# Forget-gate weights moved into shared front-phase slots, and the MoE overflow block given its own selection tiles and one weight staging tile

A Trainium2 kernel in Tile, reviewed for correctness before it was run.

## The reference

~~~python
import jax, jax.numpy as jnp
from jax import lax
import numpy as np
D_MODEL = 2048
BATCH = 1
SEQ = 256
DEPTH = 1
CHUNK = 128
SGU_GROUPS = 8
SGU_GROUP_DIM = D_MODEL // 16
SGU_WIDTH = SGU_GROUPS * SGU_GROUP_DIM
FOX_HEADS = 8
HEAD_DIM = 128
FOX_WIDTH = FOX_HEADS * HEAD_DIM
Q_BLOCK = 128
N_GROUPS = 4
EXPERTS_PER_GROUP = 8
N_EXPERTS = N_GROUPS * EXPERTS_PER_GROUP
TOP_K = 2
D_EXPERT = D_MODEL // 4
EXPERT_BLOCK = 128
EPS = 1e-6
OFF_U = 0
OFF_V = OFF_U + SGU_WIDTH
OFF_Q = OFF_V + SGU_WIDTH
OFF_K = OFF_Q + FOX_WIDTH
OFF_VA = OFF_K + FOX_WIDTH
OFF_F = OFF_VA + FOX_WIDTH
OFF_GATE = OFF_F + FOX_HEADS
IN_COLS = OFF_GATE + 2 * D_MODEL
kernel_name = 'hybrid_sgu_fox_hmoe_block'
def rms_norm(x, g):
    xf = x.astype(jnp.float32)
    y = xf * lax.rsqrt(jnp.mean(xf * xf, axis=-1, keepdims=True) + EPS)
    return (y * g.astype(jnp.float32)).astype(x.dtype)
def layer_norm(x, g, b):
    xf = x.astype(jnp.float32)
    mu = jnp.mean(xf, axis=-1, keepdims=True)
    var = jnp.mean(jnp.square(xf - mu), axis=-1, keepdims=True)
    y = (xf - mu) * lax.rsqrt(var + EPS)
    return (y * g.astype(jnp.float32) + b.astype(jnp.float32)).astype(x.dtype)
def chunked_sgu(u, v, ln_g, ln_b, w_s, b_s):
    B, S, _ = u.shape
    nc = S // CHUNK
    v = layer_norm(v, ln_g, ln_b)
    vg = v.reshape(B, nc, CHUNK, SGU_GROUPS, SGU_GROUP_DIM)
    causal = jnp.tril(jnp.ones((CHUNK, CHUNK), dtype=bool))
    w = jnp.where(causal[None], w_s, jnp.zeros_like(w_s))
    s = jnp.einsum('gts,bcsgd->bctgd', w, vg) + b_s.T[None, None, :, :, None]
    return u * s.reshape(B, S, SGU_WIDTH)
def forgetting_attention(q, k, v, f_logit, q_g, k_g):
    B, S, H, Dh = q.shape
    q = rms_norm(q, q_g)
    k = rms_norm(k, k_g)
    log_f = jax.nn.log_sigmoid(f_logit.astype(jnp.float32))
    c = jnp.cumsum(log_f, axis=1)
    c_k = c.transpose(0, 2, 1)
    nb = S // Q_BLOCK
    qb = q.reshape(B, nb, Q_BLOCK, H, Dh).transpose(1, 0, 2, 3, 4)
    cqb = c.reshape(B, nb, Q_BLOCK, H).transpose(1, 0, 3, 2)
    kpos = jnp.arange(S)
    scale = HEAD_DIM ** -0.5
    def block(args):
        qi, cqi, i = args
        s = jnp.einsum('bqhd,bkhd->bhqk', qi, k).astype(jnp.float32) * scale
        s = s + cqi[..., :, None] - c_k[:, :, None, :]
        qpos = i * Q_BLOCK + jnp.arange(Q_BLOCK)
        s = jnp.where(qpos[:, None] >= kpos[None, :], s, -jnp.inf)
        p = jax.nn.softmax(s, axis=-1)
        return jnp.einsum('bhqk,bkhd->bqhd', p.astype(v.dtype), v)
    o = lax.map(block, (qb, cqb, jnp.arange(nb)))
    return o.transpose(1, 0, 2, 3, 4).reshape(B, S, H * Dh)
def hierarchical_moe(h, w_rg, b_rg, w_re, b_re, w_g, w_u, w_d):
    B, S, D = h.shape
    T = B * S
    xt = h.reshape(T, D)
    g_logits = (xt @ w_rg + b_rg).astype(jnp.float32)
    g_prob = jax.nn.softmax(g_logits, axis=-1)
    grp = jnp.argmax(g_logits, axis=-1)
    p_grp = jnp.take_along_axis(g_prob, grp[:, None], axis=1)
    e_logits = (xt @ w_re + b_re).astype(jnp.float32).reshape(T, N_GROUPS, EXPERTS_PER_GROUP)
    e_logits = jnp.take_along_axis(e_logits, grp[:, None, None], axis=1)[:, 0]
    top_v, top_i = lax.top_k(e_logits, TOP_K)
    w_top = jax.nn.softmax(top_v, axis=-1) * p_grp
    eid = grp[:, None] * EXPERTS_PER_GROUP + top_i
    A = T * TOP_K
    eid_f = eid.reshape(A)
    tok_f = jnp.repeat(jnp.arange(T, dtype=jnp.int32), TOP_K)
    gate_f = w_top.reshape(A)
    order = jnp.argsort(eid_f)
    e_sorted = eid_f[order]
    counts = jnp.bincount(eid_f, length=N_EXPERTS)
    starts = jnp.cumsum(counts) - counts
    padded = ((counts + EXPERT_BLOCK - 1) // EXPERT_BLOCK) * EXPERT_BLOCK
    pad_ends = jnp.cumsum(padded)
    pad_starts = pad_ends - padded
    dest = pad_starts[e_sorted] + (jnp.arange(A) - starts[e_sorted])
    P = A + N_EXPERTS * EXPERT_BLOCK
    NB = P // EXPERT_BLOCK
    buf_tok = jnp.full((P,), T, dtype=jnp.int32).at[dest].set(tok_f[order])
    buf_gate = jnp.zeros((P,), jnp.float32).at[dest].set(gate_f[order])
    blk_e = jnp.minimum(jnp.searchsorted(pad_ends, jnp.arange(NB) * EXPERT_BLOCK, side='right'), N_EXPERTS - 1)
    x_pad = jnp.concatenate([xt, jnp.zeros((1, D), xt.dtype)], axis=0)
    xb = x_pad[buf_tok].reshape(NB, EXPERT_BLOCK, D)
    def expert_block(args):
        xi, e = args
        return (jax.nn.silu(xi @ w_g[e]) * (xi @ w_u[e])) @ w_d[e]
    yb = lax.map(expert_block, (xb, blk_e)).reshape(P, D)
    y = jnp.zeros((T + 1, D), jnp.float32).at[buf_tok].add(yb.astype(jnp.float32) * buf_gate[:, None])[:T]
    return y.astype(h.dtype).reshape(B, S, D)
def setup_inputs(seed: int = 0) -> dict:
    key = jax.random.key(seed)
    ks = jax.random.split(key, 24)
    f32 = jnp.float32
    nrm = lambda k, shape, s: jax.random.normal(k, shape, f32) * s
    L = DEPTH
    return {
        'x': jax.random.normal(ks[0], (BATCH, SEQ, D_MODEL), f32),
        'norm1_g': 1.0 + nrm(ks[1], (L, D_MODEL), 0.05),
        'w_in': nrm(ks[2], (L, D_MODEL, IN_COLS), D_MODEL ** -0.5),
        'b_gate': nrm(ks[3], (L, 2 * D_MODEL), 0.1),
        'b_forget': 2.0 + nrm(ks[4], (L, FOX_HEADS), 0.5),
        'sgu_ln_g': 1.0 + nrm(ks[5], (L, SGU_WIDTH), 0.05),
        'sgu_ln_b': nrm(ks[6], (L, SGU_WIDTH), 0.05),
        'w_spatial': nrm(ks[7], (L, SGU_GROUPS, CHUNK, CHUNK), CHUNK ** -0.5),
        'b_spatial': 1.0 + nrm(ks[8], (L, SGU_GROUPS, CHUNK), 0.1),
        'q_norm_g': 1.0 + nrm(ks[9], (L, HEAD_DIM), 0.05),
        'k_norm_g': 1.0 + nrm(ks[10], (L, HEAD_DIM), 0.05),
        'w_proj_sgu': nrm(ks[11], (L, SGU_WIDTH, D_MODEL), SGU_WIDTH ** -0.5),
        'w_proj_fox': nrm(ks[12], (L, FOX_WIDTH, D_MODEL), FOX_WIDTH ** -0.5),
        'w_out': nrm(ks[13], (L, D_MODEL, D_MODEL), D_MODEL ** -0.5),
        'norm2_g': 1.0 + nrm(ks[14], (L, D_MODEL), 0.05),
        'w_router_group': nrm(ks[15], (L, D_MODEL, N_GROUPS), D_MODEL ** -0.5),
        'b_router_group': nrm(ks[16], (L, N_GROUPS), 0.01),
        'w_router_expert': nrm(ks[17], (L, D_MODEL, N_EXPERTS), D_MODEL ** -0.5),
        'b_router_expert': nrm(ks[18], (L, N_EXPERTS), 0.01),
        'w_expert_gate': nrm(ks[19], (L, N_EXPERTS, D_MODEL, D_EXPERT), D_MODEL ** -0.5),
        'w_expert_up': nrm(ks[20], (L, N_EXPERTS, D_MODEL, D_EXPERT), D_MODEL ** -0.5),
        'w_expert_down': nrm(ks[21], (L, N_EXPERTS, D_EXPERT, D_MODEL), D_EXPERT ** -0.5),
    }
def reference(x, norm1_g, w_in, b_gate, b_forget, sgu_ln_g, sgu_ln_b, w_spatial, b_spatial,
              q_norm_g, k_norm_g, w_proj_sgu, w_proj_fox, w_out, norm2_g,
              w_router_group, b_router_group, w_router_expert, b_router_expert,
              w_expert_gate, w_expert_up, w_expert_down):
    B, S, D = x.shape
    for l in range(DEPTH):
        h = rms_norm(x, norm1_g[l])
        z = h @ w_in[l]
        u = jax.nn.gelu(z[..., OFF_U:OFF_V])
        v = jax.nn.gelu(z[..., OFF_V:OFF_Q])
        q = z[..., OFF_Q:OFF_K].reshape(B, S, FOX_HEADS, HEAD_DIM)
        k = z[..., OFF_K:OFF_VA].reshape(B, S, FOX_HEADS, HEAD_DIM)
        va = z[..., OFF_VA:OFF_F].reshape(B, S, FOX_HEADS, HEAD_DIM)
        f_logit = z[..., OFF_F:OFF_GATE] + b_forget[l]
        gates = jax.nn.sigmoid(z[..., OFF_GATE:] + b_gate[l])
        g_sgu = gates[..., :D]
        g_fox = gates[..., D:]
        y_sgu = chunked_sgu(u, v, sgu_ln_g[l], sgu_ln_b[l], w_spatial[l], b_spatial[l]) @ w_proj_sgu[l]
        y_fox = forgetting_attention(q, k, va, f_logit, q_norm_g[l], k_norm_g[l]) @ w_proj_fox[l]
        x = x + (g_sgu * y_sgu + g_fox * y_fox) @ w_out[l]
        h2 = rms_norm(x, norm2_g[l])
        x = x + hierarchical_moe(h2, w_router_group[l], b_router_group[l], w_router_expert[l],
                                 b_router_expert[l], w_expert_gate[l], w_expert_up[l], w_expert_down[l])
    return x
_drawn_inputs = setup_inputs
def setup_inputs(seed=0):
    import zlib
    import numpy as np
    out = dict(_drawn_inputs(seed))
    spreads = {}
    factors = {'sgu_ln_b': 3.322, 'b_router_group': 5.253, 'b_router_expert': 3.875, 'k_norm_g': 2.794}
    for name, (base, spread) in spreads.items():
        noise = np.random.default_rng([zlib.crc32(name.encode()), seed]).standard_normal(out[name].shape)
        drawn = base * np.exp(spread * noise) if base else spread * noise
        out[name] = __import__('jax').numpy.asarray(drawn.astype(out[name].dtype))
    for name, factor in factors.items():
        out[name] = (out[name] * factor).astype(out[name].dtype)
    return out
~~~

## The kernel before

This version deadlocked:

~~~text
DeadlockException: Deadlock detected!
Tile wo_6343 (needed by I-6236, BassTileConditionalBlock from kernel.py::496) is waiting for a slot of tag 'xT' of pool 'moe' (bufs=2); only 1 of that tag's slots is held (by xT_5822), but this control-flow block can't start until as many are free as its body uses.
Tile ew_6576 (needed by I-6577, InstDMACopy from kernel.py::327) is waiting for a slot of tag 'ew' (without tag= or offset=, a tile's tag is its name) of pool 'ra' (bufs=2); all of that tag's slots are held by ew_5872, ew_6033.
Tile ew_6580 (needed by I-6581, InstDMACopy from kernel.py::327) is waiting for a slot of tag 'ew' (without tag= or offset=, a tile's tag is its name) of pool 'rb' (bufs=2); all of that tag's slots are held by ew_6035, ew_6037.
If the tiles on a line above must be live at the same time, raise bufs= for their tag or give some of them another tag.
  line 657, in kernel: with tile.TileContext(nc) as tc:
~~~

~~~python
from contextlib import ExitStack
import concourse.bass as bass
import concourse.tile as tile
from concourse import mybir
from concourse._compat import with_exitstack
from concourse.masks import make_identity
F32 = mybir.dt.float32
F32R = mybir.dt.float32r
BF16 = mybir.dt.bfloat16
I32 = mybir.dt.int32
AF = mybir.ActivationFunctionType
ALU = mybir.AluOpType
AX = mybir.AxisListType
P = 128
S = 256
D = 2048
NT = 2
KT = 16
SW = 1024
NH = 8
NG = 4
EPG = 8
NE = NG * EPG
DE = 512
CAP = 32
EPS = 1e-6
OVER_AT = 1
NEG = -1.0e30
@with_exitstack
def hybrid_block(ctx: ExitStack, tc: tile.TileContext, a, out, dbg=None):
    nc = tc.nc
    PSUM = bass.MemoryType.PSUM
    cp = ctx.enter_context(tc.tile_pool(name="const", bufs=1))
    def ctile(shape, dt, name):
        return cp.tile(shape, dt, tag=name, name=name)
    x1 = ctile([P, NT, D], F32, "x1")
    g1T = ctile([P, KT], F32, "g1T")
    g2T = ctile([P, KT], F32, "g2T")
    g2p = ctile([P, KT], F32, "g2p")
    wr = ctile([P, KT, NG + NE], F32, "wr")
    br = ctile([P, NG + NE], F32, "br")
    qkg = ctile([P, 2], F32, "qkg")
    bsT = ctile([P, NH], F32, "bsT")
    bfr = ctile([P, NH], F32, "bfr")
    wf = ctile([P, KT, NH], F32, "wf")
    wfs = ctile([P, KT, 2, NH], F32R, "wfs")
    ident = ctile([P, P], F32, "ident")
    identb = ctile([P, P], BF16, "identb")
    ones = ctile([P, P], F32, "ones")
    onesb = ctile([P, P], BF16, "onesb")
    triu = ctile([P, P], F32, "triu")
    striub = ctile([P, P], BF16, "striub")
    onstril = ctile([P, 2, P], F32, "onstril")
    negtri = ctile([P, P], BF16, "negtri")
    mhalf = ctile([P, NH], F32, "mhalf")
    eps_t = ctile([P, 1], F32, "eps_t")
    rstd = ctile([P, NT], F32, "rstd")
    rstd2 = ctile([P, NT], F32, "rstd2")
    ss = ctile([P, NT, 4], F32, "ss")
    desc = ctile([P, EPG], F32, "desc")
    iota1 = ctile([P, CAP], F32, "iota1")
    small = ctx.enter_context(tc.tile_pool(name="small", bufs=2))
    def rsqrt(y, v):
        n = v.shape[1]
        nc.gpsimd.tensor_tensor(y, v, mhalf[:, :n], ALU.pow)
        t = small.tile([P, NH], F32, tag="rsq", name="rsq")[:, :n]
        nc.vector.tensor_tensor(t, v, y, ALU.mult)
        nc.vector.tensor_tensor(t, t, y, ALU.mult)
        nc.vector.tensor_scalar(t, t, -0.5, 1.5, ALU.mult, ALU.add)
        nc.vector.tensor_tensor(y, y, t, ALU.mult)
    front = ExitStack()
    hps = ExitStack()
    hp = hps.enter_context(tc.tile_pool(name="hp", bufs=1, side="right"))
    fr = front.enter_context(tc.tile_pool(name="ring", bufs=3))
    sp = front.enter_context(tc.tile_pool(name="split", bufs=2))
    tp = front.enter_context(tc.tile_pool(name="ftmp", bufs=1))
    zp = front.enter_context(tc.tile_pool(name="zps", bufs=4, space=PSUM))
    trp = front.enter_context(tc.tile_pool(name="trps", bufs=2, space=PSUM))
    scp = front.enter_context(tc.tile_pool(name="scps", bufs=2, space=PSUM))
    hT = [hp.tile([P, KT, S], F32R, tag=f"hT{i}", name=f"hT{i}") for i in range(2)]
    sT = [hp.tile([P, NH, S], F32R, tag=f"sT{i}", name=f"sT{i}") for i in range(2)]
    oT = [hp.tile([P, NH, S], F32R, tag=f"oT{i}", name=f"oT{i}") for i in range(2)]
    def ring():
        return fr.tile([P, 8, 512], F32, tag="w", name="w")
    nc.sync.dma_start(g1T, a["g1T"])
    xt = ring().rearrange("p a b -> p (a b)").rearrange("p (k t) -> p k t", k=KT)
    for i in range(4):
        sl = slice(4 * i, 4 * i + 4)
        nc.sync.dma_start(xt[:, sl], a["xT"][:, sl])
    nc.gpsimd.memset(mhalf, -0.5)
    nc.gpsimd.memset(eps_t, EPS)
    make_identity(nc, ident)
    nc.gpsimd.memset(ones, 1.0)
    nc.gpsimd.memset(onesb, 1.0)
    nc.gpsimd.memset(onstril, 1.0)
    def affine(o, i, op, cm, pat, fill):
        nc.gpsimd.affine_select(out=o, in_=i, compare_op=op, fill=fill, base=0,
                                pattern=[[pat, P]], channel_multiplier=cm)
    affine(triu, ones, ALU.is_ge, -1, 1, 0.0)
    affine(onstril[:, 1, :], ones, ALU.is_gt, 1, -1, 0.0)
    affine(striub, onesb, ALU.is_gt, -1, 1, 0.0)
    nc.gpsimd.memset(negtri, 0.0)
    affine(negtri, negtri, ALU.is_ge, 1, -1, NEG)
    nc.gpsimd.tensor_copy(identb, ident)
    ii = small.tile([P, CAP], I32, tag="ii", name="ii", bufs=1)
    nc.gpsimd.iota(ii, pattern=[[1, CAP]], base=1, channel_multiplier=0)
    nc.gpsimd.tensor_copy(iota1, ii)
    nc.vector.tensor_scalar(desc, iota1[:, 0:EPG], -1.0, float(EPG + 1), ALU.mult, ALU.add)
    for i in range(4):
        sl = slice(4 * i, 4 * i + 4)
        nc.vector.tensor_tensor(xt[:, sl], xt[:, sl], g1T[:, sl].unsqueeze(2).to_broadcast([P, 4, S]), ALU.mult)
        nc.scalar.activation(hT[0][:, sl], xt[:, sl], AF.Copy)
        nc.vector.tensor_tensor(hT[1][:, sl], xt[:, sl], hT[0][:, sl].bitcast(F32), ALU.subtract)
    def load_half(src, pieces=1):
        w = ring()
        q = 8 // pieces
        for i in range(pieces):
            nc.sync.dma_start(w[:, i * q:(i + 1) * q], src[:, i * q:(i + 1) * q])
        return w
    def product(halves, lhs, pieces=1):
        z = [zp.tile([P, 512], F32, tag="z", name="z") for _ in range(NT)]
        n = 8 * len(halves)
        c = 0
        for src, kt0 in halves:
            w = load_half(src, pieces)
            for j in range(4):
                wv = w[:, 2 * j:2 * j + 2]
                wh = sp.tile([P, 2, 512], F32R, tag="wh", name="wh")
                wl = sp.tile([P, 2, 512], F32R, tag="wl", name="wl")
                nc.scalar.activation(wh, wv, AF.Copy)
                nc.vector.tensor_tensor(wl, wv, wh.bitcast(F32), ALU.subtract)
                for i in range(2):
                    kt = kt0 + 2 * j + i
                    for tb in range(NT):
                        hi = lhs[0][:, kt, tb * P:(tb + 1) * P]
                        lo = lhs[1][:, kt, tb * P:(tb + 1) * P]
                        nc.tensor.matmul(z[tb], hi, wh[:, i], start=(c == 0), stop=False)
                        nc.tensor.matmul(z[tb], hi, wl[:, i], start=False, stop=False)
                        nc.tensor.matmul(z[tb], lo, wh[:, i], start=False, stop=(c == n - 1))
                    c += 1
        return z
    def z_chunk(c, pieces=1):
        src = a["w_in"][c]
        return product([(src[:, 0:8], 0), (src[:, 8:16], 8)], hT, pieces)
    T = ExitStack()
    tpool = T.enter_context(tc.tile_pool(name="tpool", bufs=1))
    v_sb = tpool.tile([P, NT, SW], F32, tag="t1", name="v_sb")
    u_sb = tpool.tile([P, NT, SW], F32, tag="t2", name="u_sb")
    z = z_chunk(0, pieces=4)
    nc.sync.dma_start(x1, a["x"])
    for t, nm in ((bfr, "b_forget"), (br, "br")):
        nc.scalar.dma_start(t, a[nm].partition_broadcast(P))
    for t, nm in ((wf, "wf"), (bsT, "bsT"), (qkg, "qkg"), (g2T, "g2T"), (g2p, "g2p"), (wr, "wr")):
        nc.scalar.dma_start(t, a[nm])
    ws = tp.tile([P, NH, P], F32, tag="m", name="ws")
    nc.scalar.dma_start(ws, a["wsT"])
    lng = tpool.tile([P, 2, SW], F32, tag="t3", name="lng")
    nc.scalar.dma_start(lng[:, 0], a["ln_g"].partition_broadcast(P))
    nc.scalar.dma_start(lng[:, 1], a["ln_b"].partition_broadcast(P))
    nc.gpsimd.affine_select(out=ws, in_=ws, compare_op=ALU.is_ge, fill=0.0, base=0,
                            pattern=[[0, NH], [1, P]], channel_multiplier=-1)
    for tb in range(NT):
        junk = v_sb.rearrange("p a b -> p (a b)")
        nc.scalar.activation(junk, x1[:, tb], AF.Square, accum_out=ss[:, tb, 0:1])
    sv = small.tile([P, NT], F32, tag="sv", name="sv")
    nc.vector.tensor_scalar(sv, ss[:, :, 0], 1.0 / D, EPS, ALU.mult, ALU.add)
    rsqrt(rstd, sv)
    def evac_act(zz, dst, func, c0):
        for tb in range(NT):
            nc.scalar.activation(dst[:, tb, c0:c0 + 512], zz[tb], func, scale=rstd[:, tb:tb + 1])
    evac_act(z, v_sb, AF.Gelu_apprx_tanh, 0)
    evac_act(z_chunk(1), v_sb, AF.Gelu_apprx_tanh, 512)
    for tb in range(NT):
        st = small.tile([P, 2, 6], F32, tag="bst", name="bst")
        for i in range(2):
            nc.vector.bn_stats(st[:, i], v_sb[:, tb, i * 512:(i + 1) * 512])
        mv = small.tile([P, 2], F32, tag="mv", name="mv")
        nc.vector.bn_aggr(mv, st)
        va_ = small.tile([P, 1], F32, tag="va_", name="va_")
        nc.vector.tensor_scalar(va_, mv[:, 1:2], EPS, None, ALU.add)
        rv = small.tile([P, 1], F32, tag="rv", name="rv")
        rsqrt(rv, va_)
        nc.vector.tensor_scalar(v_sb[:, tb], v_sb[:, tb], mv[:, 0:1], rv, ALU.subtract, ALU.mult)
        nc.vector.tensor_tensor(v_sb[:, tb], v_sb[:, tb], lng[:, 0], ALU.mult)
        nc.vector.tensor_tensor(v_sb[:, tb], v_sb[:, tb], lng[:, 1], ALU.add)
    evac_act(z_chunk(2), u_sb, AF.Gelu_apprx_tanh, 0)
    evac_act(z_chunk(3), u_sb, AF.Gelu_apprx_tanh, 512)
    for g in range(NH):
        sl = slice(g * P, (g + 1) * P)
        s_ps = scp.tile([P, 512], F32, tag="sc", name="s_ps")[:, :S].rearrange("p (a b) -> p a b", a=NT)
        nc.tensor.matmul(s_ps, ws[:, g], v_sb[:, :, sl], start=True, stop=True)
        nc.vector.scalar_tensor_tensor(u_sb[:, :, sl], s_ps, bsT[:, g:g + 1], u_sb[:, :, sl], ALU.add, ALU.mult)
    def split_out(dst, idx, ps):
        nc.scalar.activation(dst[0][idx], ps, AF.Copy)
        nc.vector.tensor_tensor(dst[1][idx], ps, dst[0][idx].bitcast(F32), ALU.subtract)
    for tb in range(NT):
        for q in range(2):
            ps = trp.tile([P, 4, P], F32, tag="tr", name="ps")
            for i in range(4):
                g = 4 * q + i
                nc.tensor.transpose(ps[:, i], u_sb[:, tb, g * P:(g + 1) * P], ident)
            split_out(sT, (slice(None), slice(4 * q, 4 * q + 4), slice(tb * P, (tb + 1) * P)), ps)
    nc.scalar.activation(wfs[:, :, 0], wf, AF.Copy)
    nc.vector.tensor_tensor(wfs[:, :, 1], wf, wfs[:, :, 0].bitcast(F32), ALU.subtract)
    lf = small.tile([P, NT, NH], F32, tag="lf", name="lf", bufs=1)
    f_ps = scp.tile([P, 512], F32, tag="sc", name="f_ps")
    for tb in range(NT):
        o = f_ps[:, tb * 16:tb * 16 + 16]
        for kt in range(KT):
            tk = slice(tb * P, (tb + 1) * P)
            nc.tensor.matmul(o, hT[0][:, kt, tk], wfs[:, kt], start=(kt == 0), stop=False)
            nc.tensor.matmul(o[:, 0:8], hT[1][:, kt, tk], wfs[:, kt, 0], start=False, stop=(kt == KT - 1))
    fb = small.tile([P, NT, 2, NH], F32, tag="fb", name="fb", bufs=1)
    fl = small.tile([P, NT, NH], F32, tag="fl", name="fl", bufs=1)
    for tb in range(NT):
        nc.vector.tensor_scalar(fb[:, tb], f_ps[:, tb * 16:tb * 16 + 16].rearrange("p (a b) -> p a b", a=2),
                                rstd[:, tb:tb + 1], None, ALU.mult)
        nc.vector.tensor_tensor(fl[:, tb], fb[:, tb, 0], fb[:, tb, 1], ALU.add)
        nc.vector.tensor_tensor(fl[:, tb], fl[:, tb], bfr, ALU.add)
    nc.vector.tensor_scalar(fb[:, :, 0], fl, -1.0, None, ALU.mult)
    nc.vector.tensor_tensor(fb[:, :, 1], fl, fb[:, :, 0], ALU.min)
    nc.scalar.activation(fb[:, :, 0], fb[:, :, 1], AF.Exp)
    nc.scalar.activation(fb[:, :, 1], fb[:, :, 0], AF.Ln, bias=1.0)
    nc.vector.tensor_scalar(fl, fl, 0.0, None, ALU.min)
    nc.vector.tensor_tensor(lf, fl, fb[:, :, 1], ALU.subtract)
    qT = tpool.tile([P, NH, S], F32, tag="t1", name="qT")
    kT = tpool.tile([P, NH, S], F32, tag="t2", name="kT")
    for which, dst in ((0, qT), (1, kT)):
        for c in range(2):
            zz = z_chunk(4 + 2 * which + c)
            for tb in range(NT):
                t = tp.tile([P, 4, P], F32, tag="zt", name="qt", bufs=4)
                tf = t.rearrange("p a b -> p (a b)")
                nc.scalar.activation(tf, zz[tb], AF.Copy, scale=rstd[:, tb:tb + 1])
                sq = tp.tile([P, 4, P], F32, tag="zt", name="sq", bufs=4)
                nc.vector.tensor_tensor(sq, t, t, ALU.mult)
                ms = small.tile([P, 4], F32, tag="ms", name="ms")
                nc.vector.tensor_reduce(ms, sq, AX.X, ALU.add)
                nc.vector.tensor_scalar(ms, ms, 1.0 / P, EPS, ALU.mult, ALU.add)
                rq = small.tile([P, 4], F32, tag="rq", name="rq")
                rsqrt(rq, ms)
                nc.vector.tensor_tensor(t, t, rq.unsqueeze(2).to_broadcast([P, 4, P]), ALU.mult)
                ps = trp.tile([P, 4, P], F32, tag="tr", name="ps")
                for i in range(4):
                    nc.tensor.transpose(ps[:, i], t[:, i], ident)
                d = dst[:, 4 * c:4 * c + 4, tb * P:(tb + 1) * P]
                if which == 0:
                    nc.vector.tensor_scalar(d, ps, qkg[:, 0:1], P ** -0.5, ALU.mult, ALU.mult)
                else:
                    nc.vector.tensor_scalar(d, ps, qkg[:, 1:2], None, ALU.mult)
    va = tpool.tile([P, NT, SW], F32, tag="t3", name="va")
    for c in range(2):
        evac_act(z_chunk(8 + c), va, AF.Copy, c * 512)
    for h in range(NH):
        dr = tpool.tile([P, 3, P], F32, tag="dr", name="dr", bufs=1)
        nc.vector.tensor_scalar(dr[:, 0], onstril[:, 1], lf[:, 0, h:h + 1], None, ALU.mult)
        nc.vector.tensor_scalar(dr[:, 1:3], onstril, lf[:, 1, h:h + 1], None, ALU.mult)
        sc = scp.tile([P, 512], F32, tag="sc", name="sc")
        b0, b1 = sc[:, 0:P], sc[:, P:3 * P]
        nc.tensor.matmul(b0, qT[:, h, 0:P], kT[:, h, 0:P], start=True, stop=False)
        nc.tensor.matmul(b0, triu, dr[:, 0], start=False, stop=False)
        nc.tensor.matmul(b0, identb, negtri, start=False, stop=True)
        nc.tensor.matmul(b1, qT[:, h, P:S], kT[:, h], start=True, stop=False)
        nc.tensor.matmul(b1, triu, dr[:, 1:3].rearrange("p a b -> p (a b)"), start=False, stop=False)
        nc.tensor.matmul(sc[:, P:2 * P], ones, dr[:, 0], start=False, stop=False)
        nc.tensor.matmul(sc[:, 2 * P:3 * P], identb, negtri, start=False, stop=True)
        mx = small.tile([P, 2], F32, tag="mx", name="mx")
        nc.vector.tensor_reduce(mx[:, 0:1], b0, AX.X, ALU.max)
        nc.vector.tensor_reduce(mx[:, 1:2], b1, AX.X, ALU.max)
        nc.vector.tensor_scalar(mx, mx, -1.0, None, ALU.mult)
        pr = tpool.tile([P, 3 * P], F32, tag="pr", name="pr", bufs=2)
        sm = small.tile([P, 2], F32, tag="sm", name="sm")
        nc.scalar.activation(pr[:, 0:P], b0, AF.Exp, bias=mx[:, 0:1], accum_out=sm[:, 0:1])
        nc.scalar.activation(pr[:, P:3 * P], b1, AF.Exp, bias=mx[:, 1:2], accum_out=sm[:, 1:2])
        nc.vector.reciprocal(sm, sm)
        nc.vector.tensor_scalar(pr[:, 0:P], pr[:, 0:P], sm[:, 0:1], None, ALU.mult)
        nc.vector.tensor_scalar(pr[:, P:3 * P], pr[:, P:3 * P], sm[:, 1:2], None, ALU.mult)
        ps = trp.tile([P, 4, P], F32, tag="tr", name="ps")
        for i in range(3):
            nc.tensor.transpose(ps[:, i], pr[:, i * P:(i + 1) * P], ident)
        pT = tpool.tile([P, 3 * P], F32, tag="pT", name="pT", bufs=2)
        nc.vector.tensor_copy(pT, ps[:, 0:3].rearrange("p a b -> p (a b)"))
        ops = trp.tile([P, 512], F32, tag="tr", name="ops")[:, :S]
        hc = slice(h * P, (h + 1) * P)
        nc.tensor.matmul(ops, va[:, 0, hc], pT[:, 0:S], start=True, stop=False)
        nc.tensor.matmul(ops[:, P:S], va[:, 1, hc], pT[:, S:3 * P], start=False, stop=True)
        split_out(oT, (slice(None), h), ops)
    T.close()
    mp = front.enter_context(tc.tile_pool(name="mp", bufs=1))
    mT = [mp.tile([P, KT, S], F32R, tag=f"mT{i}", name=f"mT{i}") for i in range(2)]
    for n in range(4):
        tt = []
        for w in range(2):
            bg = tp.tile([P, 512], F32, tag="bg", name="bg", bufs=2)
            c0 = w * D + n * 512
            nc.scalar.dma_start(bg, a["b_gate"][c0:c0 + 512].partition_broadcast(P))
            zz = z_chunk(10 + 2 * n + w)
            for tb in range(NT):
                t = tp.tile([P, 4, P], F32, tag="zt", name="gt", bufs=4).rearrange("p a b -> p (a b)")
                nc.vector.scalar_tensor_tensor(t, zz[tb], rstd[:, tb:tb + 1], bg, ALU.mult, ALU.add)
                nc.scalar.activation(t, t, AF.Tanh, scale=0.5)
                tt.append(t)
        src = a["w_proj"][n]
        y1 = product([(src[:, 0:8], 0)], sT)
        y2 = product([(src[:, 8:16], 0)], oT)
        m = tp.tile([P, NT, 512], F32, tag="m", name="m")
        for tb in range(NT):
            nc.vector.scalar_tensor_tensor(m[:, tb], tt[tb], 1.0, y1[tb], ALU.add, ALU.mult)
            nc.vector.scalar_tensor_tensor(tt[2 + tb], tt[2 + tb], 1.0, y2[tb], ALU.add, ALU.mult)
            nc.vector.tensor_tensor(m[:, tb], m[:, tb], tt[2 + tb], ALU.add)
            ps = trp.tile([P, 4, P], F32, tag="tr", name="ps")
            for i in range(4):
                nc.tensor.transpose(ps[:, i], m[:, tb, i * P:(i + 1) * P], ident)
            ix = (slice(None), slice(4 * n, 4 * n + 4), slice(tb * P, (tb + 1) * P))
            nc.scalar.activation(mT[0][ix], ps, AF.Copy, scale=0.5)
            nc.vector.scalar_tensor_tensor(mT[1][ix], ps, 0.5, mT[0][ix].bitcast(F32), ALU.mult, ALU.subtract)
    hps.close()
    ra = ctx.enter_context(tc.tile_pool(name="ra", bufs=2, side="right"))
    pools = [ra, None]
    names = ("we_g", "we_u", "we_d")
    ew = []
    def load_expert(upto):
        while len(ew) < min(upto, 3 * NE):
            i = len(ew)
            t = pools[(i // 2) % 2].tile([P, KT, DE], F32, tag="ew", name="ew")
            e = i // 3
            nc.sync.dma_start(t.rearrange("p a b -> p (a b)"), a[names[i % 3]][e * P:(e + 1) * P])
            ew.append(t)
    r_ps = [scp.tile([P, 512], F32, tag="sc", name="r_ps")[:, :NG + NE] for _ in range(NT)]
    for n in range(4):
        src = a["w_out"][n]
        zz = product([(src[:, 0:8], 0), (src[:, 8:16], 8)], mT)
        if n == 1:
            load_expert(2)
        for tb in range(NT):
            xs = x1[:, tb, n * 512:(n + 1) * 512]
            nc.vector.tensor_tensor(xs, xs, zz[tb], ALU.add)
            sq = tp.tile([P, 4, P], F32, tag="zt", name="sq", bufs=4)
            nc.scalar.activation(sq.rearrange("p a b -> p (a b)"), xs, AF.Square, accum_out=ss[:, tb, n:n + 1])
            ps = trp.tile([P, 4, P], F32, tag="tr", name="ps")
            for i in range(4):
                nc.tensor.transpose(ps[:, i], xs[:, i * P:(i + 1) * P], ident)
            xT = tp.tile([P, 4, P], F32, tag="zt", name="xT", bufs=4)
            nc.vector.tensor_tensor(xT, ps, g2T[:, 4 * n:4 * n + 4].unsqueeze(2).to_broadcast([P, 4, P]), ALU.mult)
            for i in range(4):
                kt = 4 * n + i
                nc.tensor.matmul(r_ps[tb], xT[:, i], wr[:, kt], start=(kt == 0), stop=(kt == KT - 1))
    s2 = small.tile([P, NT], F32, tag="s2", name="s2")
    nc.vector.tensor_reduce(s2, ss, AX.X, ALU.add)
    nc.vector.tensor_scalar(s2, s2, 1.0 / D, EPS, ALU.mult, ALU.add)
    rsqrt(rstd2, s2)
    lg = small.tile([P, NT, 36], F32, tag="lg", name="lg", bufs=1)
    for tb in range(NT):
        nc.vector.scalar_tensor_tensor(lg[:, tb], r_ps[tb], rstd2[:, tb:tb + 1], br, ALU.mult, ALU.add)
    front.close()
    if dbg is not None:
        nc.sync.dma_start(dbg[:, 0:2 * D], x1.rearrange("p a b -> p (a b)"))
        nc.sync.dma_start(dbg[:, 2 * D:2 * D + 72], lg.rearrange("p a b -> p (a b)"))
    pools[1] = ctx.enter_context(tc.tile_pool(name="rb", bufs=2))
    mo = ctx.enter_context(tc.tile_pool(name="moe", bufs=1))
    gup = ctx.enter_context(tc.tile_pool(name="gup", bufs=2, space=PSUM))
    trm = ctx.enter_context(tc.tile_pool(name="trm", bufs=1, space=PSUM))
    yp = ctx.enter_context(tc.tile_pool(name="yp", bufs=1, space=PSUM))
    xgp = ctx.enter_context(tc.tile_pool(name="xgp", bufs=2, space=PSUM))
    scm = ctx.enter_context(tc.tile_pool(name="scm", bufs=2, space=PSUM))
    load_expert(4)
    def rt(shape, name, dt=F32):
        return mo.tile(shape, dt, tag=name, name=name)
    def over(t, n):
        return t.unsqueeze(2).to_broadcast([P, t.shape[1], n])
    tt, ts, stt = nc.vector.tensor_tensor, nc.vector.tensor_scalar, nc.vector.scalar_tensor_tensor
    red = nc.vector.tensor_reduce
    def first_max(v, n, name):
        mx = rt([P, NT], name + "m")
        red(mx, v, AX.X, ALU.max)
        k = rt([P, NT, n], name + "k")
        tt(k, v, over(mx, n), ALU.is_equal)
        tt(k, k, desc[:, EPG - n:].unsqueeze(1).to_broadcast([P, NT, n]), ALU.mult)
        km = rt([P, NT], name + "km")
        red(km, k, AX.X, ALU.max)
        oh = rt([P, NT, n], name + "oh")
        tt(oh, k, over(km, n), ALU.is_equal)
        return mx, oh
    gl = lg[:, :, 0:NG]
    gm, goh = first_max(gl, NG, "g")
    gd = rt([P, NT, NG], "gd")
    tt(gd, gl, over(gm, NG), ALU.subtract)
    nc.scalar.activation(gd, gd, AF.Exp)
    pick = rt([P, NT, NG, EPG], "pick")
    goh4 = goh.unsqueeze(3).to_broadcast([P, NT, NG, EPG])
    tt(pick, lg[:, :, NG:].rearrange("p t (g e) -> p t g e", g=NG), goh4, ALU.mult)
    e8 = rt([P, NT, EPG], "e8")
    red(e8, pick.rearrange("p t g e -> p t e g"), AX.X, ALU.add)
    m1, oh1 = first_max(e8, EPG, "a")
    e8b = rt([P, NT, EPG], "e8b")
    stt(e8b, oh1, -3.0e38, e8, ALU.mult, ALU.add)
    m2, oh2 = first_max(e8b, EPG, "b")
    o1 = rt([P, NT, NG, EPG], "o1")
    o2 = rt([P, NT, NG, EPG], "o2")
    oo = rt([P, NT, NE], "oo")
    ob = rt([P, NT, NE], "ob", BF16)
    for o, oh in ((o1, oh1), (o2, oh2)):
        tt(o, goh4, oh.unsqueeze(2).to_broadcast([P, NT, NG, EPG]), ALU.mult)
    o1f, o2f = (o.rearrange("p t g e -> p t (g e)") for o in (o1, o2))
    tt(ob, o1f, o2f, ALU.add)
    tt(oo, o1f, o2f, ALU.add)
    c_ps = scm.tile([P, 512], F32, tag="sc", name="c_ps")
    nc.tensor.matmul(c_ps[:, 0:NE], striub, ob[:, 0], start=True, stop=True)
    nc.tensor.matmul(c_ps[:, NE:2 * NE], striub, ob[:, 1], start=True, stop=False)
    nc.tensor.matmul(c_ps[:, NE:2 * NE], onesb, ob[:, 0], start=False, stop=True)
    nc.tensor.matmul(c_ps[:, 2 * NE:3 * NE], onesb, ob[:, 0], start=True, stop=False)
    nc.tensor.matmul(c_ps[:, 2 * NE:3 * NE], onesb, ob[:, 1], start=False, stop=True)
    pos1 = rt([P, NT, NE], "pos1")
    stt(pos1, c_ps[:, 0:2 * NE].rearrange("p (t e) -> p t e", t=NT), 1.0, oo, ALU.add, ALU.mult)
    cnt = rt([P, NE], "cnt")
    nc.vector.tensor_copy(cnt, c_ps[:, 2 * NE:3 * NE])
    gw = rt([P, NT, NE], "gw")
    w1 = rt([P, NT], "w1")
    w2 = rt([P, NT], "w2")
    gs = rt([P, NT], "gs")
    red(gs, gd, AX.X, ALU.add)
    tt(w2, m2, m1, ALU.subtract)
    nc.scalar.activation(w2, w2, AF.Exp)
    ts(w1, w2, 1.0, None, ALU.add)
    tt(w1, w1, gs, ALU.mult)
    nc.vector.reciprocal(w1, w1)
    tt(w2, w2, w1, ALU.mult)
    for tb in range(NT):
        ts(gw[:, tb], o1f[:, tb], w1[:, tb:tb + 1], None, ALU.mult)
        stt(gw[:, tb], o2f[:, tb], w2[:, tb:tb + 1], gw[:, tb], ALU.mult, ALU.add)
    acc = mo.tile([P, NT, D], F32, tag="acc", name="acc")
    SL = 4 * CAP
    def gather(q):
        es = slice(4 * q, 4 * q + 4)
        eq = mo.tile([P, NT, 4, CAP], F32, tag="eq", name="eq", bufs=2)
        tt(eq, pos1[:, :, es].unsqueeze(3).to_broadcast([P, NT, 4, CAP]),
           iota1.unsqueeze(1).unsqueeze(1).to_broadcast([P, NT, 4, CAP]), ALU.is_equal)
        sel = mo.tile([P, NT, SL], F32, tag="sel", name="sel", bufs=2)
        for tb in range(NT):
            ts(sel[:, tb], eq[:, tb].rearrange("p a b -> p (a b)"), rstd2[:, tb:tb + 1], None, ALU.mult)
        tt(eq, eq, gw[:, :, es].unsqueeze(3).to_broadcast([P, NT, 4, CAP]), ALU.mult)
        xT = mo.tile([P, KT, SL], F32, tag="xT", name="xT", bufs=2)
        for k4 in range(4):
            ps = xgp.tile([P, 4, SL], F32, tag="xg", name="ps")
            for i in range(4):
                for tb in range(NT):
                    nc.tensor.matmul(ps[:, i], x1[:, tb, 4 * k4 + i::KT], sel[:, tb], start=(tb == 0), stop=(tb == NT - 1))
            tt(xT[:, 4 * k4:4 * k4 + 4], ps, over(g2p[:, 4 * k4:4 * k4 + 4], SL), ALU.mult)
        gt_ps = trm.tile([P, 512], F32, tag="tr", name="gt_ps")
        for tb in range(NT):
            nc.tensor.transpose(gt_ps[:, tb * P:(tb + 1) * P], eq[:, tb].rearrange("p a b -> p (a b)"), ident)
        gt = mo.tile([P, S], F32, tag="gt", name="gt", bufs=2)
        nc.vector.tensor_copy(gt, gt_ps[:, :S])
        return xT, gt
    def hidden(xT, el, wt):
        ps = gup.tile([P, 512], F32, tag="gu", name="ps")[:, :P]
        for kt in range(KT):
            for j in range(4):
                nc.tensor.matmul(ps[32 * j:32 * j + 32], xT[:, kt, el * CAP:(el + 1) * CAP], wt[:, kt, j::4],
                                 start=(kt == 0), stop=(kt == KT - 1))
        return ps
    def silu_mul(g_ps, u_ps):
        t = mo.tile([P, P], F32, tag="th", name="t", bufs=2)
        nc.scalar.activation(t, g_ps, AF.Tanh, scale=0.5)
        stt(t, t, 1.0, g_ps, ALU.add, ALU.mult)
        stt(t, t, 0.5, u_ps, ALU.mult, ALU.mult)
        h_ps = trm.tile([P, 512], F32, tag="tr", name="h_ps")[:, :P]
        nc.tensor.transpose(h_ps, t, ident)
        h = mo.tile([P, 4, CAP], F32, tag="h", name="h", bufs=2)
        nc.scalar.activation(h, h_ps.rearrange("p (a b) -> p a b", a=4), AF.Copy)
        return h
    def down(h, wd, y, p0):
        y_ps = yp.tile([P, 512], F32, tag="y", name="y_ps")
        for j in range(4):
            for c in range(4):
                nc.tensor.matmul(y_ps[32 * c:32 * c + 32], h[:, j], wd[:, j, c * 512:(c + 1) * 512],
                                 start=(j == 0), stop=(j == 3))
        for c in range(4):
            o, i = y[p0:p0 + CAP, c * 512:(c + 1) * 512], y_ps[32 * c:32 * c + 32]
            if c % 2:
                nc.scalar.activation(o, i, AF.Copy)
            else:
                nc.vector.tensor_copy(o, i)
    thr = rt([P, 7], "thr")
    ts(thr, iota1[:, 0:7], float(CAP), None, ALU.mult)
    nbx = rt([P, NE, 7], "nbx")
    tt(nbx, over(cnt, 7), thr.unsqueeze(1).to_broadcast([P, NE, 7]), ALU.is_gt)
    nb = rt([P, NE], "nb")
    red(nb, nbx, AX.X, ALU.add)
    nov = rt([P, 1], "nov")
    red(nov, nb, AX.X, ALU.add)
    novi = rt([P, 1], "novi", I32)
    nc.vector.tensor_copy(novi, nov)
    def overflow():
        n_over = nc.values_load(novi[0:1, 0:1], min_val=0, max_val=15)
        with tc.If(n_over > 0):
            base = rt([P, NE], "base")
            cum = rt([P, NE], "cum")
            nc.vector.tensor_copy(cum, nb)
            for sh in (1, 2, 4, 8, 16):
                nc.vector.tensor_copy(base, cum)
                tt(cum[:, sh:], base[:, sh:], base[:, :NE - sh], ALU.add)
            tt(base, cum, nb, ALU.subtract)
            ix = rt([P, 1], "ix")
            nc.vector.memset(ix, 0.0)
            pio = rt([P, 4], "pio", I32)
            nc.gpsimd.iota(pio, pattern=[[1, 4]], base=0, channel_multiplier=4)
            piof = rt([P, 4], "piof")
            nc.vector.tensor_copy(piof, pio)
            with tc.For_i(0, n_over, 1):
                overflow_block(base, cum, ix, piof)
    def overflow_block(base, cum, ix, piof):
        ind = rt([P, NE], "ind")
        t = rt([P, NE], "indt")
        ts(t, cum, ix, None, ALU.is_gt)
        stt(ind, base, ix, t, ALU.is_le, ALU.mult)
        sc1 = rt([P, 4], "sc1")
        tt(t, ind, base, ALU.mult)
        red(sc1[:, 0:1], t, AX.X, ALU.add)
        tt(t, ind, iota1, ALU.mult)
        red(sc1[:, 1:2], t, AX.X, ALU.add)
        tt(sc1[:, 2:3], ix, sc1[:, 0:1], ALU.subtract)
        ts(sc1[:, 2:3], sc1[:, 2:3], 1.0, float(CAP), ALU.add, ALU.mult)
        ts(sc1[:, 3:4], sc1[:, 1:2], -1.0, float(4 * P), ALU.add, ALU.mult)
        rowf = rt([P, 4], "rowf")
        ts(rowf, piof, sc1[:, 3:4], None, ALU.add)
        row = rt([P, 4], "row", I32)
        nc.vector.tensor_copy(row, rowf)
        sel = mo.tile([P, NT, SL], F32, tag="sel", name="sel", bufs=2)[:, :, 0:CAP]
        geq = mo.tile([P, NT, SL], F32, tag="eq", name="geq", bufs=2)[:, :, 0:CAP]
        pv = rt([P, NT, 2], "pv")
        for i, src in ((0, pos1), (1, gw)):
            for tb in range(NT):
                tt(t, src[:, tb], ind, ALU.mult)
                red(pv[:, tb, i:i + 1], t, AX.X, ALU.add)
        for tb in range(NT):
            ts(pv[:, tb, 0:1], pv[:, tb, 0:1], sc1[:, 2:3], None, ALU.subtract)
            ts(sel[:, tb], iota1, pv[:, tb, 0:1], rstd2[:, tb:tb + 1], ALU.is_equal, ALU.mult)
            ts(geq[:, tb], iota1, pv[:, tb, 0:1], pv[:, tb, 1:2], ALU.is_equal, ALU.mult)
        xo = mo.tile([P, KT, CAP], F32, tag="xo", name="xo")
        ps = xgp.tile([P, 4, SL], F32, tag="xg", name="ps").rearrange("p a b -> p (a b)").rearrange("p (k c) -> p k c", c=CAP)
        for kt in range(KT):
            for tb in range(NT):
                nc.tensor.matmul(ps[:, kt], x1[:, tb, kt::KT], sel[:, tb], start=(tb == 0), stop=(tb == NT - 1))
        tt(xo, ps, over(g2p, CAP), ALU.mult)
        gt_ps = trm.tile([P, 512], F32, tag="tr", name="gt_ps")
        for tb in range(NT):
            nc.tensor.transpose(gt_ps[0:CAP, tb * P:(tb + 1) * P], geq[:, tb], ident)
        gt = mo.tile([P, S], F32, tag="gt", name="gt", bufs=2)
        nc.vector.tensor_copy(gt[0:CAP], gt_ps[0:CAP, :S])
        def piece(name, i):
            t = mo.tile([P, KT, SL], F32, tag="xT", name="wo", bufs=2).rearrange("p a b -> p (a b)")
            nc.gpsimd.indirect_dma_start(
                out=t, out_offset=None, in_=a[name].rearrange("r (i c) -> (r i) c", i=4),
                in_offset=bass.IndirectOffsetOnAxis(ap=row[:, i:i + 1], axis=0))
            return t
        hs = []
        for name in names[:2]:
            h_ps = gup.tile([P, 512], F32, tag="gu", name="h_ps")[:, :P]
            for i in range(4):
                w = piece(name, i).rearrange("p (k d) -> p k d", k=4)
                for k in range(4):
                    kt = 4 * i + k
                    for j in range(4):
                        nc.tensor.matmul(h_ps[32 * j:32 * j + 32], xo[:, kt], w[:, k, j::4],
                                         start=(kt == 0), stop=(kt == KT - 1))
            hs.append(h_ps)
        h = silu_mul(*hs)
        y = mo.tile([P, D], F32, tag="y", name="yo")
        y_ps = yp.tile([P, 512], F32, tag="y", name="y_ps")
        for j in range(4):
            w = piece("we_d", j)
            for c in range(4):
                nc.tensor.matmul(y_ps[32 * c:32 * c + 32], h[:, j], w[:, c * 512:(c + 1) * 512],
                                 start=(j == 0), stop=(j == 3))
        for c in range(4):
            nc.vector.tensor_copy(y[0:CAP, c * 512:(c + 1) * 512], y_ps[32 * c:32 * c + 32])
        for c in range(4):
            for tb in range(NT):
                cs = slice(c * 512, (c + 1) * 512)
                ps = scm.tile([P, 512], F32, tag="sc", name="ps")
                nc.tensor.matmul(ps, gt[0:CAP, tb * P:(tb + 1) * P], y[0:CAP, cs], start=True, stop=True)
                tt(acc[:, tb, cs], acc[:, tb, cs], ps, ALU.add)
        ts(ix, ix, 1.0, None, ALU.add)
    nxt = gather(0)
    for q in range(NE // 4):
        xT, gt = nxt
        y = mo.tile([P, D], F32, tag="y", name="y")
        for el in range(4):
            e = 4 * q + el
            load_expert(3 * e + 7)
            wg, wu, wd = ew[3 * e:3 * e + 3]
            g_ps = hidden(xT, el, wg)
            u_ps = hidden(xT, el, wu)
            h = silu_mul(g_ps, u_ps)
            down(h, wd.rearrange("p a b -> p (a b)").rearrange("p (j n) -> p j n", j=4), y, el * CAP)
            if el == 1 and q + 1 < NE // 4:
                nxt = gather(q + 1)
        for c in range(4):
            for tb in range(NT):
                cs = slice(c * 512, (c + 1) * 512)
                ps = scm.tile([P, 512], F32, tag="sc", name="ps")
                nc.tensor.matmul(ps, gt[:, tb * P:(tb + 1) * P], y[:, cs], start=True, stop=True)
                tt(acc[:, tb, cs], (x1 if q == 0 else acc)[:, tb, cs], ps, ALU.add)
                if q == NE // 4 - 1:
                    nc.sync.dma_start(out[tb * P:(tb + 1) * P, cs], acc[:, tb, cs])
        if q == OVER_AT:
            overflow()
def layout(inputs):
    import numpy as np
    g = {k: np.asarray(v) for k, v in inputs.items()}
    c = np.ascontiguousarray
    def ktile(w):
        return w.reshape(-1, P, w.shape[1]).transpose(1, 0, 2)
    def chunks(w):
        return [ktile(w[:, i:i + 512]) for i in range(0, w.shape[1], 512)]
    x = g["x"][0]
    w = g["w_in"][0]
    order = [w[:, SW:2 * SW], w[:, 0:SW], w[:, 2 * SW:5 * SW]]
    g0 = 5 * SW + NH
    for n in range(4):
        order += [w[:, g0 + n * 512:g0 + (n + 1) * 512], w[:, g0 + D + n * 512:g0 + D + (n + 1) * 512]]
    wp = np.concatenate([g["w_proj_sgu"][0], g["w_proj_fox"][0]], axis=0)
    return {
        "x": c(x.reshape(NT, P, D).transpose(1, 0, 2)),
        "xT": c(ktile(c(x.T))),
        "g1T": c(g["norm1_g"][0].reshape(KT, P).T),
        "g2T": c(g["norm2_g"][0].reshape(KT, P).T),
        "g2p": c(g["norm2_g"][0].reshape(P, KT)),
        "w_in": c(np.stack([t for o in order for t in chunks(o)])),
        "wf": c(ktile(w[:, 5 * SW:5 * SW + NH])),
        "b_forget": c(g["b_forget"][0]),
        "b_gate": c(g["b_gate"][0]),
        "ln_g": c(g["sgu_ln_g"][0]),
        "ln_b": c(g["sgu_ln_b"][0]),
        "wsT": c(g["w_spatial"][0].transpose(2, 0, 1)),
        "bsT": c(g["b_spatial"][0].T),
        "qkg": c(np.stack([g["q_norm_g"][0], g["k_norm_g"][0]], axis=1)),
        "w_proj": c(np.stack(chunks(wp))),
        "w_out": c(np.stack(chunks(g["w_out"][0]))),
        "wr": c(ktile(np.concatenate([g["w_router_group"][0], g["w_router_expert"][0]], axis=1))),
        "br": c(np.concatenate([g["b_router_group"][0], g["b_router_expert"][0]])),
        "we_g": c(g["w_expert_gate"][0].reshape(NE * P, KT * DE)),
        "we_u": c(g["w_expert_up"][0].reshape(NE * P, KT * DE)),
        "we_d": c(g["w_expert_down"][0].reshape(NE * P, 4 * D)),
    }
def kernel(**inputs):
    import concourse.bacc as bacc
    from concourse.bass_utils import run_bass_kernel_spmd
    arrays = layout(inputs)
    nc = bacc.Bacc("TRN2", target_bir_lowering=False, num_devices=1)
    a, feed = {}, {}
    for name, v in arrays.items():
        feed[f"in_{name}_dram"] = v
        a[name] = nc.dram_tensor(f"in_{name}_dram", v.shape, mybir.dt.from_np(v.dtype), kind="ExternalInput").ap()
    o = nc.dram_tensor("out_0_dram", (S, D), F32, kind="ExternalOutput").ap()
    with tile.TileContext(nc) as tc:
        hybrid_block(tc, a, o)
    r = run_bass_kernel_spmd(nc, [feed], core_ids=[0])
    return r.results[0]["out_0_dram"].reshape(1, S, D)
~~~

## The change

The overflow block could not be scheduled because its weight pieces wanted both slots of the "xT" tag while the gathered tokens of the next expert quad held one. The block now stages all twelve weight pieces through a single "xT" slot. Its selection, gate and transposed-gate tiles get private tags. To pay for those tiles, `wf` and `wfs` leave the constant pool and borrow the "bg" and "wh" slots, which the front phase already owns.

~~~diff
--- before.py
+++ after.py
@@ -41,10 +41,8 @@
     br = ctile([P, NG + NE], F32, "br")
     qkg = ctile([P, 2], F32, "qkg")
     bsT = ctile([P, NH], F32, "bsT")
     bfr = ctile([P, NH], F32, "bfr")
-    wf = ctile([P, KT, NH], F32, "wf")
-    wfs = ctile([P, KT, 2, NH], F32R, "wfs")
     ident = ctile([P, P], F32, "ident")
     identb = ctile([P, P], BF16, "identb")
     ones = ctile([P, P], F32, "ones")
     onesb = ctile([P, P], BF16, "onesb")
@@ -149,11 +147,13 @@
     z = z_chunk(0, pieces=4)
     nc.sync.dma_start(x1, a["x"])
     for t, nm in ((bfr, "b_forget"), (br, "br")):
         nc.scalar.dma_start(t, a[nm].partition_broadcast(P))
-    for t, nm in ((wf, "wf"), (bsT, "bsT"), (qkg, "qkg"), (g2T, "g2T"), (g2p, "g2p"), (wr, "wr")):
+    for t, nm in ((bsT, "bsT"), (qkg, "qkg"), (g2T, "g2T"), (g2p, "g2p"), (wr, "wr")):
         nc.scalar.dma_start(t, a[nm])
+    wf = tp.tile([P, 512], F32, tag="bg", name="wf", bufs=2)[:, :KT * NH].rearrange("p (a b) -> p a b", a=KT)
     ws = tp.tile([P, NH, P], F32, tag="m", name="ws")
+    nc.scalar.dma_start(wf, a["wf"])
     nc.scalar.dma_start(ws, a["wsT"])
     lng = tpool.tile([P, 2, SW], F32, tag="t3", name="lng")
     nc.scalar.dma_start(lng[:, 0], a["ln_g"].partition_broadcast(P))
     nc.scalar.dma_start(lng[:, 1], a["ln_b"].partition_broadcast(P))
@@ -199,8 +199,10 @@
             for i in range(4):
                 g = 4 * q + i
                 nc.tensor.transpose(ps[:, i], u_sb[:, tb, g * P:(g + 1) * P], ident)
             split_out(sT, (slice(None), slice(4 * q, 4 * q + 4), slice(tb * P, (tb + 1) * P)), ps)
+    wfs = sp.tile([P, 2, 512], F32R, tag="wh", name="wfs").rearrange("p a b -> p (a b)")
+    wfs = wfs[:, :KT * 2 * NH].rearrange("p (a b c) -> p a b c", a=KT, b=2)
     nc.scalar.activation(wfs[:, :, 0], wf, AF.Copy)
     nc.vector.tensor_tensor(wfs[:, :, 1], wf, wfs[:, :, 0].bitcast(F32), ALU.subtract)
     lf = small.tile([P, NT, NH], F32, tag="lf", name="lf", bufs=1)
     f_ps = scp.tile([P, 512], F32, tag="sc", name="f_ps")
@@ -525,10 +527,10 @@
         rowf = rt([P, 4], "rowf")
         ts(rowf, piof, sc1[:, 3:4], None, ALU.add)
         row = rt([P, 4], "row", I32)
         nc.vector.tensor_copy(row, rowf)
-        sel = mo.tile([P, NT, SL], F32, tag="sel", name="sel", bufs=2)[:, :, 0:CAP]
-        geq = mo.tile([P, NT, SL], F32, tag="eq", name="geq", bufs=2)[:, :, 0:CAP]
+        sel = rt([P, NT, CAP], "selo")
+        geq = rt([P, NT, CAP], "geqo")
         pv = rt([P, NT, 2], "pv")
         for i, src in ((0, pos1), (1, gw)):
             for tb in range(NT):
                 tt(t, src[:, tb], ind, ALU.mult)
@@ -545,12 +547,13 @@
         tt(xo, ps, over(g2p, CAP), ALU.mult)
         gt_ps = trm.tile([P, 512], F32, tag="tr", name="gt_ps")
         for tb in range(NT):
             nc.tensor.transpose(gt_ps[0:CAP, tb * P:(tb + 1) * P], geq[:, tb], ident)
-        gt = mo.tile([P, S], F32, tag="gt", name="gt", bufs=2)
+        gt = rt([P, S], "gto")
         nc.vector.tensor_copy(gt[0:CAP], gt_ps[0:CAP, :S])
+        wo = mo.tile([P, KT, SL], F32, tag="xT", name="wo", bufs=2).rearrange("p a b -> p (a b)")
         def piece(name, i):
-            t = mo.tile([P, KT, SL], F32, tag="xT", name="wo", bufs=2).rearrange("p a b -> p (a b)")
+            t = wo
             nc.gpsimd.indirect_dma_start(
                 out=t, out_offset=None, in_=a[name].rearrange("r (i c) -> (r i) c", i=4),
                 in_offset=bass.IndirectOffsetOnAxis(ap=row[:, i:i + 1], axis=0))
             return t
~~~

## The check

The check is the build for the chip, then a run in the instruction-level simulator with its race detector on. The run must end, and the outputs must be finite and agree with the reference within bounds. The ways it can end:

A. it passes
B. a data race: two accesses to the same memory (SBUF, PSUM or DRAM) that nothing orders, a PSUM bank conflict among them
C. a semaphore race: a wait that different increments can meet, or an increment or clear that is not ordered with a wait and can change what the wait sees
D. deadlock or hang: instructions wait on each other for ever, whether the build finds the cycle, the simulator stops, or the run times out
E. NaN or inf turns up in an output or on the way
F. wrong values: finite, but they differ from the reference by more than the check allows
G. a read of memory that was never written or still holds another tile's data, or an access out of bounds
H. the build refuses the kernel: no space, an operand or instruction that the hardware rules do not allow, or a check of the builder such as low-precision accumulation
I. the chip stops the program with an error

## The review, before the run

**Overflow block against slots (most doubtful).** `overflow()` runs after q=1. At that point `nxt = gather(2)` has been traced, so xT(2) holds one of two "xT" slots. xT(1) is freed by the last `hidden` of that quad. The old `piece` created twelve `wo` tiles and so demanded both slots. Now `wo` is created once per body, so the block demands one, and one is free. xT(3) comes later in code order and takes the slot `wo` leaves.

A block may wait on several tags, so the others need counting:
- "gu" (bufs=2) needs 2, and q=1's pairs are all evacuated.
- "sc" (2) needs 2. The combine tiles of q=1 end in `tt(acc…)`.
- "tr" (1) is used by `gt_ps`, then `h_ps`. gather(2)'s use ends at its copy.
- PSUM "y" (1) and "xg" (2) need 1 each, and both are free.
- SBUF "y" (1) is free after q=1's combine. "th" and "h" need 1 of 2.
- "selo", "geqo", "gto", "xo", "ind" and the rest are used only by the block.
- gt(2) stays live across the block, but "gt" is no longer used inside it.

The "ew" lines of the old report look like consequences. The four slots hold ew 24–27, whose readers are the expert-8 and expert-9 code after the block. Once the block schedules, those readers run and free the slots.

**One staging tile for twelve gathers.** Each `indirect_dma_start` into `wo` overwrites what the previous matmuls read. All of these are accesses to one tracked tile, so each DMA waits for the matmuls and each matmul waits for its DMA. This is serial but acyclic. `we_d` pieces start after the last `we_u` matmul, and `h` needs only the two `h_ps` banks.

**`wf` in "bg".** The slice holds KT*NH = 128 of 512 elements. The DMA writes all 128, and the two `wfs` instructions read them. The next "bg" tiles are the gate biases, much later, with two slots. No cycle.

**`wfs` in "wh".** The view is 16*2*8 = 256 of 1024 elements. `wfs[:, :, 0]` and `wfs[:, :, 1]` write all of them, and the unused tail is never read. The dtype stays F32R. In tag order it sits between z_chunk(3) and z_chunk(4). The f_ps matmuls that release it need only hT and an "sc" bank, so z_chunk(4) cannot be locked out.

**Space.** Removed from const: 512 + 1024 = 1536 bytes per partition. Added to moe: 256 + 256 + 1024 = 1536. By count, the MoE phase is about 23040 (const) + 1440 (small) + 2*65536 (ra, rb) + 57152 (moe) = 212704 bytes. The SBUF page of the Trainium skill leaves about 208 KiB usable (212992), so the margin is thin but the total equals the previous version's. The front phase shrinks. PSUM is 2+1+1+2+2 = 8 banks.

**PSUM accumulation.** `hidden` and `down` interleave four groups in one bank, each in its own 32-partition quadrant. The PSUM page of the Trainium skill makes a start clear bits per bank and quadrant, so these are independent. Groups sharing a quadrant (`ps[:, kt]`, f_ps, c_ps) finish before the next starts.

**Overflow arithmetic.** The row is 512e + 4p + i, matching the "(r i) c" view. Thresholds are 32…224, so two full experts make 7 + 7 = 14 blocks, and the most that 512 assignments can make is 15 (counts 225, 225 and 62: 7 + 7 + 1), which `max_val=15` just allows. `pv` minus (k+1)*32 gives 1..32 against `iota1`. `gt` and `y` are written and read only in rows 0:CAP. With about 16 tokens per expert the loop may well not run at all.

**Numerics.** The hi/lo split products, log-sigmoid, decay matmuls, top-2 selection and tanh-form gates are untouched and match the reference algebraically. `selo` and `geqo` have the same contents as the old sliced tiles.

**Least trust.** The reservation for the conditional block at `wo = mo.tile(… tag="xT" …)`: another tag could have been blocked behind the reported one. The count above finds none.

A 0.76, B 0.03, C 0.02, D 0.09, E 0.01, F 0.03, G 0.02, H 0.03, I 0.01

Forecast: A.

## The result

The version passed the check.

## Why

The earlier version's report decides most of this. In code order, `gather(2)` is traced at q=1, el=1 and allocates an "xT" tile. `overflow()` follows at the end of q=1, and the readers of that tile, the `hidden` calls of experts 8 to 11, come after the block.

In the old code the block was the waiter. `piece` made twelve `wo` tiles under "xT", so the body wanted both slots. The holder was `xT_5822`, which by code order is the tile of `gather(2)`. Its readers take "gu" tiles that the code writes after the block's `h_ps`, so they could not go first. The block waited for a tile whose release lay behind the block.

The new line `wo = mo.tile([P, KT, SL], F32, tag="xT", name="wo", bufs=2)` stands outside `piece`, so the body uses one slot. The tile of `gather(1)` is last read by expert 7's `hidden`, before the block, so that slot comes free. Leaving the `tile()` call inside `piece` would have kept the demand for two and the same deadlock, as the earlier run shows.

The two "ew" lines of the old report were consequences. `load_expert` puts 24 and 25 in `ra`, 26 and 27 in `rb`. 24 to 26 belong to expert 8 and 27 to expert 9. The waiters `ew_6576` and `ew_6580` fit 28 and 30, loaded after the block. No "ew" line changed, and the build now completes.

One staging tile stays correct because each piece is consumed before the next is fetched. `w = piece(name, i)` is followed by its matmuls, and only then comes the next call. Tile orders each DMA after the matmuls that read the old bytes. Fetching four pieces first and multiplying afterwards would have made every matmul read the last piece (not run).

`wf` and `wfs` are safe in borrowed slots because of when they live. `wf` sits in "bg", whose next tiles are the gate biases after `T.close()`. `wfs` sits in "wh" between z_chunk(3) and z_chunk(4). Besides `wfs` itself, the matmuls that release it need `hT` and an "sc" bank, and neither waits on z_chunk(4). Every element of both views, 128 and 256 of them, is written before it is read.

The move also pays for the new tags. `selo`, `geqo` and `gto` add 256 + 256 + 1024 = 1536 bytes per partition, and `wf` and `wfs` give back 512 + 1024. With the review's total of 212704 against about 208 KiB, keeping both in `const` would have gone over (not run).

Several things stay open. The result does not say whether `n_over` exceeded zero. With 512 assignments over 32 experts and `CAP = 32`, the average is 16, so the loop body may never have executed. The pass then shows that the block can be scheduled, not that its values are right. Nor is it shown that private tags for `sel`, `geq` and `gt` were needed: the old report names only "xT" for the block, and by code order at least one slot of each of those tags is free at the block.

## On a chip

Nothing shown ran on a chip. `down` has ScalarE and VectorE read different quadrants of one bank. Tile is expected to keep accesses to one bank of one tile apart; should the two overlap, the PSUM page of the Trainium skill reports such pairs on different quadrants as clean on trn2. The code's overflow path, with its indirect DMA, remains untested on hardware and possibly in the simulator too.

## The review in hindsight

The forecast was right. The deciding step was to place `gather(2)` before the block and its readers after it, and then to count demand against what was free: "Now `wo` is created once per body, so the block demands one, and one is free." It went on to count every other tag the block reserves, which was the right place to look for a second blockage behind the reported one.

It also read the "ew" lines as consequences and identified the holders as 24 to 27. The pool rule `(i // 2) % 2` and the order of the `load_expert` calls bear this out. The space balance of 1536 bytes each way was worked out, and the build found room.

It said the loop "may well not run at all". That limits what a pass proves about the overflow arithmetic, though the forecast stands.

## What to carry to other kernels

When a control-flow block shares a slot tag with the code around it, count the slots its body uses (at most `bufs`) and compare them with `bufs` less the other tiles, not used in its body, that are live across the block. If the readers of a live tile cannot run before the block, the block must not need that tile's slot. Before one staging tile the size of a piece replaces several, check that the last reader of each piece is written before the next fetch. When new tags are added near the space limit, add up the bytes on both sides of the change.
